# A change to a kernel

A Trainium2 kernel in Tile. Each change is traced through the code before it is run; then its result is given, and at the end why.

## The inputs

From the reference program:

~~~python
D_MODEL = 1024
BATCH = 1
SEQ = 512
DEPTH = 2
N_MIXERS = 2
N_GLA_LAYERS = (DEPTH + 1) // 2
N_SWA_LAYERS = DEPTH // 2
GLA_HEADS = 4
GLA_DK = D_MODEL // 2
GLA_DV = D_MODEL
GLA_HK = GLA_DK // GLA_HEADS
GLA_HV = GLA_DV // GLA_HEADS
GLA_GATE_RANK = 16
GLA_GATE_NORMALIZER = 16.0
GLA_CHUNK = 64
GLA_IN = 2 * GLA_DK + 2 * GLA_DV + GLA_GATE_RANK
SWA_HEAD_DIM = 64
SWA_Q_HEADS = D_MODEL // SWA_HEAD_DIM
SWA_GROUP = 8
SWA_KV_HEADS = SWA_Q_HEADS // SWA_GROUP
SWA_WINDOW = 128
SWA_BLOCK = SWA_WINDOW
SWA_IN = (SWA_Q_HEADS + 2 * SWA_KV_HEADS) * SWA_HEAD_DIM
D_FF = 4 * D_MODEL
NORM_EPS = 1e-6
kernel_name = "hybrid_gla_swa_sink_sqrelu_sandwich"
_drawn_inputs = setup_inputs
def setup_inputs(seed: int = 0) -> dict:
    key = jax.random.key(seed)
    ks = jax.random.split(key, 20)
    def dense(k, shape, fan_in):
        return jax.random.normal(k, shape, jnp.float32) * (fan_in ** -0.5)
    def gain(k, shape):
        return 1.0 + 0.05 * jax.random.normal(k, shape, jnp.float32)
    def bias(k, shape):
        return 0.02 * jax.random.normal(k, shape, jnp.float32)
    return {
        "x": jax.random.normal(ks[0], (BATCH, SEQ, D_MODEL), jnp.float32),
        "ln_mix_pre": gain(ks[1], (DEPTH, D_MODEL)),
        "ln_mix_post": gain(ks[2], (DEPTH, D_MODEL)),
        "ln_mlp_pre": gain(ks[3], (DEPTH, D_MODEL)),
        "ln_mlp_post": gain(ks[4], (DEPTH, D_MODEL)),
        "gla_w_in": dense(ks[5], (N_GLA_LAYERS, D_MODEL, GLA_IN), D_MODEL),
        "gla_w_gate_up": dense(ks[6], (N_GLA_LAYERS, GLA_GATE_RANK, GLA_DK), GLA_GATE_RANK),
        "gla_b_gate_up": bias(ks[7], (N_GLA_LAYERS, GLA_DK)),
        "gla_g_norm": gain(ks[8], (N_GLA_LAYERS, GLA_HV)),
        "gla_w_out": dense(ks[9], (N_GLA_LAYERS, GLA_DV, D_MODEL), GLA_DV),
        "swa_w_in": dense(ks[10], (N_SWA_LAYERS, D_MODEL, SWA_IN), D_MODEL),
        "swa_b_in": bias(ks[11], (N_SWA_LAYERS, SWA_IN)),
        "swa_sinks": 0.5 * jax.random.normal(ks[12], (N_SWA_LAYERS, SWA_Q_HEADS), jnp.float32),
        "swa_w_out": dense(ks[13], (N_SWA_LAYERS, SWA_Q_HEADS * SWA_HEAD_DIM, D_MODEL), SWA_Q_HEADS * SWA_HEAD_DIM),
        "swa_b_out": bias(ks[14], (N_SWA_LAYERS, D_MODEL)),
        "mlp_w_up": dense(ks[15], (DEPTH, D_MODEL, D_FF), D_MODEL),
        "mlp_w_down": dense(ks[16], (DEPTH, D_FF, D_MODEL), D_FF),
    }
def setup_inputs(seed=0):
    import zlib
    import numpy as np
    out = dict(_drawn_inputs(seed))
    spreads = {}
    factors = {'gla_b_gate_up': 8.0, 'swa_sinks': 8.0}
    for name, (base, spread) in spreads.items():
        noise = np.random.default_rng([zlib.crc32(name.encode()), seed]).standard_normal(out[name].shape)
        drawn = base * np.exp(spread * noise) if base else spread * noise
        out[name] = __import__('jax').numpy.asarray(drawn.astype(out[name].dtype))
    for name, factor in factors.items():
        out[name] = (out[name] * factor).astype(out[name].dtype)
    return out
~~~

## The kernel

This version passes the check below. Parts that the changes do not touch are left out, as marked.

~~~python
from contextlib import ExitStack
from itertools import chain, islice
import concourse.bass as bass
import concourse.tile as tile
from concourse import mybir
from concourse._compat import with_exitstack
F32 = mybir.dt.float32
F32R = mybir.dt.float32r
U32 = mybir.dt.uint32
AF = mybir.ActivationFunctionType
ALU = mybir.AluOpType
P = 128
D = 1024
T = 512
NT = T // P
NK = D // P
FF = 4096
NF = FF // P
EPS = 1e-6
HV = 256
NEG = -3.0e38
TAIL = 8
CUTS = (0, 128, 258, 386, 642, 643, 653, 655)
NCONST = CUTS[-1]
NAHEAD = 4
SEVEN = 7
IN_SLOTS = (2, 3, 4, 5)
ROWS = (slice(0, 64), slice(64, 128))
START = "P1 X0a P3 X0b X1 B0 C0 W0 W1 W2 q0 q1 x0a r0 s0a x0b X2 x1a t0a w0a x1b X3 s0b w1a s1a h0a t0b w0b t1a w2a w1b q2 W3 x2a s1b t1b h1a h0b x2b s2a h1b w2b t2a h2a w3a s2b q3 t2b w3b x3a h2b s3a x3b s3b t3a t3b h3a h3b"
ADD, SCALE, TURN, TURN_UP = 7, 11, 9, 7
NOSYNC = mybir.DependencyInfo(mybir.DependencyClass.NoSync, mybir.DependencyReason.DATA)
@with_exitstack
def trunk(ctx: ExitStack, tc: tile.TileContext, x, vecs, g_qk, g_vg, g_lr, g_up, g_out,
          s_qkv, s_sinks, s_out, m_up, m_down, consts, out):
    nc = tc.nc
    act, dve, pe, pool = nc.scalar, nc.vector, nc.tensor, nc.gpsimd
    const = ctx.enter_context(tc.tile_pool(name="const", bufs=1))
    rawp = ctx.enter_context(tc.tile_pool(name="rawp", bufs=4))
    wp = ctx.enter_context(tc.tile_pool(name="wp", bufs=10))
    bcp = ctx.enter_context(tc.tile_pool(name="bcp", bufs=2))
    xp = ctx.enter_context(tc.tile_pool(name="xp", bufs=4))
    sp = ctx.enter_context(tc.tile_pool(name="sp", bufs=25))
    tp = ctx.enter_context(tc.tile_pool(name="tp", bufs=17))
    st = ctx.enter_context(tc.tile_pool(name="st", bufs=48))
    ppool = {n: ctx.enter_context(tc.tile_pool(name="p" + n, bufs=b, space=bass.MemoryType.PSUM))
             for n, b in (("mm", 2), ("ob", 2), ("sc", 2), ("tp", 2))}
    nm = [0]
    def name(s):
        nm[0] += 1
        return f"{s}_{nm[0]}"
    def slot(shape, dt=F32, n="s"):
        return sp.tile(shape, dt, tag="s", name=name(n))
    def half(shape, dt=F32, n="t"):
        return tp.tile(shape, dt, tag="t", name=name(n))
    def small(w, n="st"):
        return st.tile([P, w], F32, tag="st", name=name(n))
    def bank(shape=(P, 512), tag="mm", n=None):
        return ppool[tag].tile(list(shape), F32, tag=tag, name=name(n or tag))
    def tbank(shape=(P, 512), n=None):
        return bank(shape, "tp", n)
    def sbank(shape=(P, 512), n=None):
        return bank(shape, "sc", n)
    def f(ap):
        return ap.bitcast(F32)
    def split(h, l, src):
        act.copy(h, src)
        dve.tensor_sub(l, src, f(h))
    act.preload_act_table_set("natural_log_exp_and_others")
    def bcast(row, v=None):
        if v is None:
            v = bcp.tile([P, D], F32, tag="bc", name=name("bc"))
        nc.sync.dma_start(v, row.partition_broadcast(P))
        return v
    x_t = [xp.tile([P, D], F32, tag="x", name=f"x_{t}") for t in range(NT)]
    def load_x(t):
        nc.sync.dma_start(x_t[t], x[t * P:(t + 1) * P, :])
    cst = const.tile([P, NCONST], F32, name="cst")
    ident, tri_f, att_mask, swa_mask, ones, sbias, gn = (cst[:, a:b] for a, b in zip(CUTS, CUTS[1:]))
    tri = const.tile([P, 130], F32R, name="tri")
    sinks = const.tile([P, 16], F32, name="sinks")
    mhalf = const.tile([P, 2], F32, name="mhalf")
    dve.memset(mhalf, -0.5)
    junk = const.tile([P, 512], F32, name="junk")
    one = const.tile([P, 1], F32, name="one")
    dve.memset(one, 1.0)
    row1 = const.tile([1, P], F32, name="row1")
    dve.memset(row1, 1.0)
    def weight(src, gain=None):
        raw = rawp.tile([P, 1024], F32, tag="raw", name=name("raw"))
        nc.sync.dma_start(raw, src)
        h = wp.tile([P, 1024], F32R, tag="w", name=name("wh"))
        l = wp.tile([P, 1024], F32R, tag="w", name=name("wl"))
        for i in range(2):
            part = slice(i * 512, (i + 1) * 512)
            if gain is None:
                split(h[:, part], l[:, part], raw[:, part])
            else:
                act.activation(h[:, part], raw[:, part], AF.Copy, scale=gain[:, i:i + 1])
                dve.scalar_tensor_tensor(out=l[:, part], in0=raw[:, part], scalar=gain[:, i:i + 1], in1=f(h[:, part]), op0=ALU.mult, op1=ALU.subtract)
        return h, l
    def rsqrt(ss, scale, n=1, base=EPS):
        v, r0, t, r = small(n), small(n), small(n), small(n)
        pool.tensor_scalar(v, ss, scale, base, ALU.mult, ALU.add)
        pool.tensor_tensor(r0, v, mhalf[:, :n], ALU.pow)
        if n == 1:
            pool.tensor_scalar(t, v, r0, r0, ALU.mult, ALU.mult)
        else:
            pool.tensor_mul(t, v, r0)
            pool.tensor_mul(t, t, r0)
        pool.tensor_scalar(t, t, -0.5, 1.5, ALU.mult, ALU.add)
        pool.tensor_mul(r, t, r0)
        return r
    def r_start(v, put=lambda i: None):
        r = small(1)
        put(act.activation(r, v, AF.Ln))
        put(act.activation(r, r, AF.Exp, scale=-0.5))
        return r
    def r_newton(r, v, put=lambda i: None):
        t = small(1)
        put(dve.tensor_scalar(t, v, r, r, ALU.mult, ALU.mult))
        put(dve.tensor_scalar(t, t, -0.5, 1.5, ALU.mult, ALU.add))
        put(dve.tensor_mul(r, t, r))
    newest = [None]
    def mm3(out_ap, lh, ll, rh, rl, first, last):
        pe.matmul(out_ap, lhsT=lh, rhs=rh, start=first, stop=False)
        pe.matmul(out_ap, lhsT=lh, rhs=rl, start=False, stop=False)
        newest[0] = pe.matmul(out_ap, lhsT=ll, rhs=rh, start=False, stop=last)
    def behind(insts, target):
        for i in insts:
            tc.add_manual_dep(i.ins, target.ins.name, NOSYNC, reason="order")
    plan, ticks = {}, [None]
    def later(when, insts):
        if ticks[0] is not None:
            plan.setdefault(when, []).extend(insts)
    def tick():
        if ticks[0] is not None:
            ticks[0] += 1
            behind(plan.pop(ticks[0], []), newest[0])
    def new_hT():
        return [(slot([P, 2, T], F32R, "hTh"), slot([P, 2, T], F32R, "hTl")) for _ in range(NK // 2)]
    class Blocks:
        def __init__(self):
            self.hl, self.f, self.s, self.r2 = {}, {}, {}, {}
        def put(self, t, q, tb):
            th, p = divmod(t, 2)
            cols = slice(p * P, (p + 1) * P)
            if p == 0:
                self.hl[th, q] = slot([P, 4, 256], F32R, "bh"), slot([P, 4, 256], F32R, "bl")
                self.f[th, q] = slot([P, 4, 256], n="bf")
            h, l = self.hl[th, q]
            split(h[:, :, cols], l[:, :, cols], tb)
            act.copy(self.f[th, q][:, :, cols], tb)
        def sums(self):
            a11, a12, a21, a22 = (self.f[i, q] for i in range(2) for q in range(2))
            r = {1: self.hl[0, 0], 2: self.hl[0, 1], 4: self.hl[1, 1]}
            def hl(m, x):
                r[m] = slot([P, 4, 256], F32R, "Sh"), slot([P, 4, 256], F32R, "Sl")
                split(*r[m], x)
            s2 = slot([P, 4, 256], n="S2")
            dve.tensor_add(a22, a21, a22)
            dve.tensor_sub(s2, a22, a11)
            hl(6, s2)
            dve.tensor_sub(a21, a11, a21)
            hl(7, a21)
            hl(5, a22)
            dve.tensor_sub(a12, a12, s2)
            hl(3, a12)
            return r
    def prenorm(t, wpre, hT):
        xt = x_t[t]
        xw = slot([P, D], n=f"xw{t}")
        if isinstance(hT, Blocks):
            for q in range(2):
                part = slice(q * 512, (q + 1) * 512)
                dve.tensor_mul(xw[:, part], xt[:, part], wpre[:, part])
                tb = tbank([P, 4, P])
                for k in range(4):
                    later(4 * t + TURN_UP, [pe.transpose(tb[:, k, :], xw[:, q * 512 + k * P:q * 512 + (k + 1) * P], ident)])
                hT.put(t, q, tb)
            return
        ss, v0 = small(2), small(1)
        for i in range(2):
            part = slice(i * 512, (i + 1) * 512)
            act.activation(junk, xt[:, part], AF.Square, accum_out=ss[:, i:i + 1])
        pool.tensor_scalar(v0, ss[:, 0:1], 1.0 / D, EPS, ALU.mult, ALU.add)
        r = rsqrt(ss[:, 1:2], 1.0 / D, base=v0)
        cols = slice(t * P, (t + 1) * P)
        for q in range(2):
            part = slice(q * 512, (q + 1) * 512)
            later(4 * t + SCALE, [dve.scalar_tensor_tensor(out=xw[:, part], in0=xt[:, part], scalar=r, in1=wpre[:, part], op0=ALU.mult, op1=ALU.mult)])
            tb = tbank([P, 4, P])
            for k in range(4):
                later(4 * t + TURN, [pe.transpose(tb[:, k, :], xw[:, q * 512 + k * P:q * 512 + (k + 1) * P], ident)])
            for kk in range(2):
                h, l = hT[2 * q + kk]
                split(h[:, :, cols], l[:, :, cols], tb[:, 2 * kk:2 * kk + 2, :])
    def square_scale(t, hT):
        ss, v0 = small(2), small(1)
        for i in range(2):
            act.activation(junk, x_t[t][:, i * 512:(i + 1) * 512], AF.Square, accum_out=ss[:, i:i + 1])
        pool.tensor_scalar(v0, ss[:, 0:1], 1.0 / D, EPS, ALU.mult, ALU.add)
        r = rsqrt(ss[:, 1:2], 1.0 / D, base=v0)
        hT.r2[t] = small(1, f"rr{t}")
        pool.tensor_mul(hT.r2[t], r, r)
    class Post:
        def __init__(self, wpost, bias=None, r2=None):
            self.w, self.bias, self.r2 = wpost, bias, r2
            self.fw, self.ss, self.v0 = {}, {}, {}
        def evac(self, t, n, acc):
            part = slice(n * 512, (n + 1) * 512)
            if n == 0:
                self.fw[t] = [half([P, 512], n=f"fw{t}") for _ in range(2)] if self.r2 else slot([P, D], n=f"fw{t}")
                self.ss[t] = small(2)
            fw, ss = self.fw[t], self.ss[t]
            if self.bias is not None:
                fo = half([P, 512])
                dve.tensor_add(fo, acc, self.bias[:, part])
                act.activation(junk, fo, AF.Square, accum_out=ss[:, n:n + 1])
                dve.tensor_mul(fw[:, part], fo, self.w[:, part])
            else:
                r2 = self.r2[t] if self.r2 else None
                act.activation(junk, acc, AF.Square, accum_out=ss[:, n:n + 1], **({"scale": r2} if self.r2 else {}))
                if self.r2:
                    dve.scalar_tensor_tensor(out=fw[n], in0=acc, scalar=r2, in1=self.w[:, part], op0=ALU.mult, op1=ALU.mult)
                else:
                    dve.tensor_mul(fw[:, part], acc, self.w[:, part])
            if n == 0:
                self.v0[t] = small(1)
                pool.tensor_scalar(self.v0[t], ss[:, 0:1], 1.0 / D, EPS, ALU.mult, ALU.add)
        def finish(self, t, dst=None):
            fw, ss = self.fw[t], self.ss[t]
            r = rsqrt(ss[:, 1:2], 1.0 / D, base=self.v0[t])
            for i in range(2):
                part = slice(i * 512, (i + 1) * 512)
                later(4 * t + ADD, [dve.scalar_tensor_tensor(out=x_t[t][:, part], in0=fw[i] if isinstance(fw, list) else fw[:, part], scalar=r, in1=x_t[t][:, part], op0=ALU.mult, op1=ALU.add)])
                if dst is not None:
                    nc.sync.dma_start(dst[t * P:(t + 1) * P, part], x_t[t][:, part])
    def natural(lhs, wd, nk, evac, tail, done=None, pre=None, n0=None, gain=None):
        nh = wd.shape[0]
        for n in range(nh):
            if n == 0 and n0 is not None:
                for t in range(NT):
                    evac(t, n, n0[t])
                continue
            acc = [bank(tag=("sc", "sc", "mm", "mm")[t] if n % 2 else ("mm", "mm", "ob", "ob")[t]) for t in range(NT)]
            tl = tail if n == nh - 1 else 0
            for kp in range((nk - tl) // 2):
                wh, wl = weight(wd[n, kp], gain)
                L = lhs(n, kp)
# ... lines 250 to 265 left out
            for kp in range((nk - tl) // 2, nk // 2):
                items.append((kp, pre[kp] if pre else weight(wd[n, kp], gain), lhs(n, kp)))
            for t in range(NT):
                tcol = slice(t * P, (t + 1) * P)
# ... lines 270 to 279 left out
    def pairs_lhs(tiles):
        return lambda n, kp: [(tiles[kp][0][:, i, :], tiles[kp][1][:, i, :]) for i in range(2)]
    def t_step(acc, w, hT, k, cols):
        if isinstance(hT, Blocks):
            (wh, wl), (h, l) = w, hT.hl[cols.start // 256, k // 4]
            mm3(acc[:, cols], wh[:, k * P:(k + 1) * P], wl[:, k * P:(k + 1) * P], h[:, k % 4], l[:, k % 4], k == 0, k == NK - 1)
            return
        (wh, wl), (h, l) = w, hT[k // 2]
        mm3(acc[:, cols], wh[:, k * P:(k + 1) * P], wl[:, k * P:(k + 1) * P],
            h[:, k % 2, cols], l[:, k % 2, cols], k == 0, k == NK - 1)
    def t_steps(src, hT, evac, n=None):
        w = weight(src)
        acc = bank(n=n)
        for k in range(NK):
            t_step(acc, w, hT, k, slice(0, T))
            if k % 2 and k < NK - 1:
                yield
        evac(acc)
        yield
    def outer_steps(lhs, wd, acc, gain=None):
        for kp in range(NK // 2):
            wh, wl = weight(wd[kp], gain)
            L = lhs(0, kp)
            for i in range(2):
                wc = slice(i * 512, (i + 1) * 512)
                for t in range(NT):
                    tcol = slice(t * P, (t + 1) * P)
                    lh, ll = L[i]
                    mm3(acc[t], lh[:, tcol], ll[:, tcol], wh[:, wc], wl[:, wc], kp + i == 0, 2 * kp + i == NK - 1)
                    if t % 2:
                        yield
    def outer(lhs, wd, evac):
        acc = [bank(tag=g) for g in ("mm", "mm", "ob", "ob")]
        yield from outer_steps(lhs, wd, acc)
        for t in range(NT):
            evac(t, acc[t])
    def t_mm(acc, w, hT, cols):
        for k in range(NK):
            t_step(acc, w, hT, k, cols)
    def t_tile(src, hT, n=None):
        acc = bank(n=n)
        t_mm(acc, weight(src), hT, slice(0, T))
        return acc
# ... lines 323 to 337 left out
    def gla(hT, first, post, done):
# ... lines 339 to 344 left out
        def vproj(hp, tail, pre=None):
            vt = []
            def ev(t, n, acc):
                v = slot([P, 2, 512], F32R, n=f"v{hp}{t}")
                split(v[:, 0, :], v[:, 1, :], acc)
                vt.append(v)
            natural(pairs_lhs(hT), g_vg[hp:hp + 1], NK, ev, tail, pre=pre)
            return vt
        v0 = vproj(0, NK, first)
        wr = rawp.tile([P, NK, P], F32, tag="raw", name=name("raw"))
        nc.sync.dma_start(wr, g_lr)
        wg = wp.tile([P, NK, P], F32R, tag="w", name=name("wg"))
# ... lines 357 to 367 left out
        def logsig(t):
            tcol = slice(t * P, (t + 1) * P)
            z = tbank(n=f"z{t}")
            newest[0] = pe.matmul(z, lhsT=z4[:, tcol], rhs=wz, start=True, stop=True)
            a = half([P, 512], n=f"la{t}")
            act.activation(a, z, AF.Abs)
            act.activation(a, a, AF.Exp, scale=-1.0)
            act.activation(a, a, AF.Ln, bias=one)
            dve.scalar_tensor_tensor(out=a, in0=z, scalar=0.0, in1=a, op0=ALU.min, op1=ALU.subtract)
            hl = slot([P, 2, 512], F32R, n=f"lahl{t}")
            split(hl[:, 0, :], hl[:, 1, :], a)
            la.append(hl)
# ... lines 380 to 415 left out
        def vproj1():
            vt = vts[1] = []
            def ev(t, acc):
                v = slot([P, 2, 512], F32R, n=f"v1{t}")
                split(v[:, 0, :], v[:, 1, :], acc)
                vt.append(v)
            return outer(pairs_lhs(hT), g_vg[1], ev)
# ... lines 423 to 425 left out
            def qev(acc):
                qf = half([P, T], n=f"qf{h}")
                dve.scalar_tensor_tensor(out=qf, in0=acc, scalar=float(P) ** -0.5, in1=e[:, 0], op0=ALU.mult, op1=ALU.mult)
                q2 = slot([P, 2, T], F32R, n=f"q2{h}")
                split(q2[:, 0, :], q2[:, 1, :], qf)
                qks[h] = [q2]
            def kev(acc):
                kf = half([P, T], n=f"kf{h}")
                dve.tensor_mul(kf, acc, e[:, 1])
                k2 = slot([P, 2, T], F32R, n=f"k2{h}")
                split(k2[:, 0, :], k2[:, 1, :], kf)
                qks[h] += [k2, kf, dec]
# ... lines 438 to 440 left out
        def attend(h):
# ... lines 442 to 461 left out
            for p in range(3):
# ... lines 463 to 467 left out
                if p:
                    dve.scalar_tensor_tensor(out=sn, in0=prev, scalar=dec[:, p - 1:p], in1=d, op0=ALU.mult, op1=ALU.add)
                else:
                    act.copy(sn, d)
                shl = half([P, 2, HV], F32R, n=f"S{h}{p}")
# ... lines 473 to 503 left out
                    for c in range(2):
                        ins.append(pe.transpose(tb[:, i, c, :], on[:, i, c * P:(c + 1) * P], ident))
                behind(ins, newest[0])
                bc = slice(2 * b * P, 2 * (b + 1) * P)
                split(oh[:, :, bc].rearrange("p c (a b) -> p c a b", b=P), ol[:, :, bc].rearrange("p c (a b) -> p c a b", b=P), tb.rearrange("p a c b -> p c a b"))
                yield Y[h][7 + b]
        Y, Z = ((1, 1, 1, 1, 1, 1, 1, 1, 1), (2, 2, 1, 2, 1, 1, 0, 1, 1), (2, 1, 2, 1, 2, 3, 1, 2, 1), (3, 3, 1, 1, 1, 1, 0, 1, 2)), (3, 1, 3, 2, 3, 0, 2, 0)
        def pull(fill, n):
            for _ in range(n):
                next(fill, None)
        def along(att, fill):
            for n in att:
                pull(fill, n)
        fill = gproj(0)
        for t in range(NT):
            logsig(t)
            pull(fill, Z[t])
        for h in range(2):
            for q in range(2):
                gates(h, q)
                pull(fill, Z[4 + 2 * h + q])
        pull(fill, 99)
        fill = chain(qk(0), qk(1))
        pull(fill, 8)
        gates(2, 0)
        pull(fill, 1)
        gates(2, 1)
        pull(fill, 1)
        fill = chain(fill, vproj1(), qk(2), gproj(1))
        along(attend(0), fill)
        along(attend(1), fill)
        gates(3, 0)
        gates(3, 1)
        while 2 not in qks or len(qks[2]) < 4:
            pull(fill, 1)
        fill = chain(fill, qk(3))
        along(attend(2), fill)
        pull(fill, 99)
        acc = [bank(tag=g) for g in ("mm", "mm", "ob", "ob")]
        fill = outer_steps(pairs_lhs(oT), g_out[0], acc, gn)
        along(attend(3), islice(fill, 17))
        pull(fill, 99)
        natural(pairs_lhs(oT), g_out, NK, post.evac, TAIL, done, n0=acc, gain=gn)
    def swa(hT, post, done):
        ahead = t_ahead([s_qkv[8], s_qkv[9], s_qkv[0], s_qkv[1]], hT)
        ka, va = ahead[:2]
        kraw = half([P, T])
        dve.tensor_scalar(kraw, ka, sbias[:, 8:9], 0.125, ALU.add, ALU.mult)
        kd = []
        for kv in range(2):
            k2 = slot([P, 2, T], F32R, "kd")
            split(k2[ROWS[kv], 0, :], k2[ROWS[kv], 1, :], kraw[ROWS[kv]])
            dve.tensor_copy(k2[ROWS[1 - kv]], k2[ROWS[kv]])
            kd.append(k2)
        vf = half([P, T])
        dve.tensor_scalar(vf, va, sbias[:, 9:10], None, ALU.add)
        vb = tbank([P, 4, P])
        for b in range(4):
            pe.transpose(vb[:, b, :], vf[:, b * P:(b + 1) * P], ident)
        vz = []
        for kv in range(2):
            for e in range(2):
                v = slot([P, 2, 4, P], F32R)
                pool.memset(f(v)[:, :, :, (1 - e) * 64:(2 - e) * 64], 0.0)
                split(v[:, 0, :, e * 64:(e + 1) * 64], v[:, 1, :, e * 64:(e + 1) * 64], vb[:, :, kv * 64:(kv + 1) * 64])
                vz.append(v)
        oT = [(slot([P, 2, T], F32R, "oh"), slot([P, 2, T], F32R, "ol")) for _ in range(4)]
        qs = {}
        def query(j, qa):
            hl = slot([P, 2, T], F32R, n=f"hl{j}")
            act.activation(hl[:, 0, :], qa, AF.Identity, bias=sbias[:, j:j + 1])
            dve.scalar_tensor_tensor(out=hl[:, 1, :], in0=qa, scalar=sbias[:, j:j + 1], in1=f(hl)[:, 0, :], op0=ALU.add, op1=ALU.subtract)
            q = qs[j] = slot([P, 2, T], F32R, n=f"q{j}")
            for e in range(2):
                for i in range(2):
                    nc.sync.dma_start(f(q)[ROWS[i], e, :], f(hl)[ROWS[e], i, :])
        def queries():
            for j in range(2, 8):
                w = weight(s_qkv[j])
                acc = bank(n=f"T{j}")
                for k in range(NK):
                    t_step(acc, w, hT, k, slice(0, T))
                    if k % 2 and k < NK - 1:
                        yield
                query(j, acc)
                yield
        blocks = [(2 * jp + jj, b) for jp in range(4) for b in range(4) for jj in range(2)]
        ps, pts, obs = {}, {}, {}
        def scores(s):
            j, b = blocks[s]
            k2, q = kd[j // 4], qs[j]
            w = P if b == 0 else 2 * P
            pc = slice(b * P, (b + 1) * P)
            win = slice((b + 1) * P - w, (b + 1) * P)
            sb = sbank([P, 2, w], n=f"sb{j}{b}")
            for e in range(2):
                for i in range(2):
                    newest[0] = pe.matmul(sb[:, e, :], lhsT=q[:, e, pc], rhs=k2[:, i, win], start=i == 0, stop=i == 1)
            p, m = half([P, 2, w + 1], n=f"p{j}{b}"), small(2, f"m{j}{b}")
            sk = sinks[:, 2 * j:2 * j + 2]
            pool.tensor_copy(p[:, :, w:w + 1], sk.rearrange("p (a b) -> p a b", b=1))
            for e in range(2):
                dve.tensor_tensor_reduce(out=p[:, e, :w], in0=sb[:, e, :], in1=swa_mask[:, 2 * P - w:], scale=1.0,
                                         scalar=sk[:, e:e + 1], op0=ALU.add, op1=ALU.max, accum_out=m[:, e:e + 1])
            ps[s] = p, m, w
        def soft(s):
            p, m, w = ps[s]
            j, b = blocks[s]
            n, den = small(2, f"n{j}{b}"), small(2, f"den{j}{b}")
            dve.tensor_scalar(n, m, -1.0, None, ALU.mult)
            for e in range(2):
                act.activation(p[:, e, :], p[:, e, :], AF.Exp, bias=n[:, e:e + 1], accum_out=den[:, e:e + 1])
            dve.reciprocal(den, den)
            act.activation(p[:, 0, :w], p[:, 0, :w], AF.Copy, scale=den[:, 0:1])
            dve.tensor_scalar(p[:, 1, :w], p[:, 1, :w], den[:, 1:2], None, ALU.mult)
        def turn(u, kb):
            b = u % 4
            if b == 0 and kb == 0:
                return
            tb = tbank([P, 2, 2, P], n=f"pT{u}{kb}")
            for jj in range(2):
                for e in range(2):
                    p, _, w = ps[2 * u + jj]
                    c = w - (2 - kb) * P
                    pe.transpose(tb[:, e, jj, :], p[:, e, c:c + P], ident)
            pth, ptl = half([P, 2, 2, P], F32R, n=f"ph{u}{kb}"), half([P, 2, 2, P], F32R, n=f"pl{u}{kb}")
            split(pth, ptl, tb)
            pts[u, kb] = pth, ptl
        def values(u, kb):
            jp, b = divmod(u, 4)
            if b == 0 and kb == 0:
                return
            if b % 2 == 0 and (b == 0 or kb == 0):
                obs[0] = bank([P, 2, 2, P], "ob", n=f"ob{u}")
            ob = obs[0]
            pth, ptl = pts.pop((u, kb))
            for e in range(2):
                v = vz[jp // 2 * 2 + e]
                mm3(ob[:, b % 2], v[:, 0, b - 1 + kb, :], v[:, 1, b - 1 + kb, :], pth[:, e], ptl[:, e], e == 0 and (kb == 0 or b == 0), e == 1 and kb == 1)
            if b % 2 == 1 and kb == 1:
                oh, ol = oT[jp]
                pc = slice((b - 1) * P, (b + 1) * P)
                split(oh[:, :, pc].rearrange("p c (a b) -> p c a b", b=P), ol[:, :, pc].rearrange("p c (a b) -> p c a b", b=P), ob.rearrange("p a c b -> p c a b"))
        for j in range(2):
            query(j, ahead[2 + j])
        fill = queries()
        pieces = (2, 2, 2, 1, 1, 1, 1, 2, 1, 2, 1, 0, 1, 0, 1, 2, 2, 1, 1, 0, 0, 1, 1, 2, 1, 1, 2, 0, 1, 1, 1, 1)
        for s in range(32 + 1 + 6):
            for stage in "fsetv":
                if stage == "s" and s < 32:
                    scores(s)
                if stage == "f" and s < 32:
                    for _ in range(pieces[s]):
                        next(fill, None)
                if stage == "e" and s < 32:
                    soft(s)
                if stage == "t" and 0 <= s - 4 < 32:
                    turn(*divmod(s - 4, 2))
                if stage == "v" and 0 <= s - 6 < 32:
                    values(*divmod(s - 6, 2))
        natural(pairs_lhs(oT), s_out, NK, post.evac, TAIL, done)
    def mlp(layer, hT, post, done):
        a = {}
        def hidden(i):
            g, j = divmod(i, 2)
            if j == 0:
                if g in IN_SLOTS:
                    a[g] = [slot([P, 2, 2, 256], n=f"a{g}") for _ in range(2)]
                else:
                    a[g] = [[half([P, 2, 256], n=f"a{g}") for _ in range(2)] for _ in range(2)]
            return [[a[g][p][:, q, j] if g in IN_SLOTS else a[g][p][q][:, j] for q in range(2)] for p in range(2)]
        def blk(g, p, q):
            return a[g][p][:, q] if g in IN_SLOTS else a[g][p][q]
        def squares(i, p, pieces):
            g, j = divmod(i, 2)
            for v in [a[g][p][:, :, j]] if g in IN_SLOTS else pieces[p]:
                act.activation(v, v, AF.Square)
        fs = [i + NF // 2 * j for i in range(NAHEAD // 2) for j in range(2)]
        def blocks(i):
            lo, hi = (rawp.tile([P, 2, 512], F32, tag="raw", name=name("raw")) for _ in range(2))
            nc.sync.dma_start(lo, m_up[layer, i].rearrange("p (a b) -> p a b", a=2))
            nc.sync.dma_start(hi, m_up[layer, i + NF // 2].rearrange("p (a b) -> p a b", a=2))
            b11, b21, b12, b22 = lo[:, 0], lo[:, 1], hi[:, 0], hi[:, 1]
            tt = slot([P, 2, 512], n=f"tt{i}")
            dve.tensor_sub(tt[:, 1], b22, b12)
            dve.tensor_sub(b12, b12, b11)
            dve.tensor_sub(tt[:, 0], b22, b12)
            return lo, hi, tt
        early = []
        accs = t_ahead([m_up[layer, i] for i in fs], hT, lambda: early.extend(blocks(NAHEAD // 2 + i) for i in range(2)))
        for i, acc in enumerate(accs):
            if i % 2 == 0:
                pieces = hidden(i // 2)
            for q in range(2):
                act.activation(pieces[i % 2][q], acc[:, q * 256:(q + 1) * 256], AF.Relu)
            squares(i // 2, i % 2, pieces)
        S = hT.sums()
        def operands(lo, hi, tt):
            def parts(src):
                n = src.shape[1] if len(src.shape) == 3 else 1
                h, l = (wp.tile([P, n, 512], F32R, tag="w", name=name("w")) for _ in range(2))
                split(h, l, src if n > 1 else src.rearrange("p (a b) -> p a b", a=1))
                return [(h[:, k], l[:, k]) for k in range(n)]
            w = {}
            w[1], w[2] = parts(lo)
            w[6], w[7] = parts(tt)
            w[5], w[3] = parts(hi)
            dve.tensor_sub(lo[:, 1], lo[:, 1], tt[:, 0])
            w[4], = parts(lo[:, 1])
            return w
        def pair(i, b):
            w = operands(*b)
            A, B, C = bank((P, 256), ("mm", "tp")[i // 2 % 2], f"A{i}"), bank((P, 256), "ob", f"B{i}"), bank((P, 256), "sc", f"C{i}")
            for m, acc in ((1, A), (2, B), (6, A), (7, C), (5, A), (3, A), (4, C)):
                (wh, wl), (h, l) = w[m], S[m]
                for k in range(4):
                    kc = slice(k * P, (k + 1) * P)
                    fresh = m in (1, 2, 7)
                    first, last = fresh and k == 0, k == 3
                    pe.matmul(acc, lhsT=wh[:, kc], rhs=h[:, k], start=first, stop=False, skip_group_check=not fresh)
                    pe.matmul(acc, lhsT=wh[:, kc], rhs=l[:, k], start=False, stop=False, skip_group_check=not fresh)
                    pe.matmul(acc, lhsT=wl[:, kc], rhs=h[:, k], start=False, stop=last, skip_group_check=not fresh)
                if m == 1:
                    pieces = hidden(i)
                    (a0l, a0h), (a1l, a1h) = pieces
                    act.copy(a0l, A)
                elif m == 2:
                    dve.tensor_add(a0l, a0l, B)
                elif m == 6:
                    act.copy(a0h, A)
                elif m == 5:
                    act.copy(a1h, A)
                    dve.tensor_add(a1h, a1h, C)
                elif m == 3:
                    act.activation(a1l, A, AF.Relu)
                    act.activation(a1h, a1h, AF.Relu)
                    squares(i, 1, pieces)
                elif m == 4:
                    dve.tensor_add(a0h, a0h, C)
                    for v in a0l, a0h:
                        act.activation(v, v, AF.Relu)
                    squares(i, 0, pieces)
                yield
        rest = iter(range(NAHEAD // 2 + 2, NF // 2))
        ready = [pair(i, b) for i, b in enumerate(early, NAHEAD // 2)]
        def begin():
            i = next(rest, None)
            if i is not None:
                ready.append(pair(i, blocks(i)))
        live, steps = [ready.pop(0)], 0
        begin()
        while live or ready:
            for g in list(live):
                if next(g, 0) == 0:
                    live.remove(g)
                    if ready:
                        live.append(ready.pop(0))
                        next(live[-1])
                        begin()
            steps += 1
            if steps == 4:
                live.append(ready.pop(0))
                begin()
        down(layer, blk, post, done)
    def down(layer, blk, post, done):
        def source(g, p, n):
            return m_down[layer, n, 2 * g + p]
        def parts(v):
            h, l = (wp.tile([P, 1024], F32R, tag="w", name=name("w")) for _ in range(2))
            split(h, l, v)
            return h, l
        def unit(v):
            hl = slot([P, 2, 2, 256], F32R, "u")
            split(hl[:, 0], hl[:, 1], v)
            return hl[:, 0], hl[:, 1]
        def product(acc, u, w, t, first, last, cont=False):
            (ah, al), (wh, wl) = u, w
            tc_ = slice(t * P, (t + 1) * P)
            for j in range(2):
                wc = slice(j * 512, (j + 1) * 512)
                kw = {"skip_group_check": cont}
                pe.matmul(acc, lhsT=ah[:, j, tc_], rhs=wh[:, wc], start=first and j == 0, stop=False, **kw)
                pe.matmul(acc, lhsT=ah[:, j, tc_], rhs=wl[:, wc], start=False, stop=False, **kw)
                newest[0] = pe.matmul(acc, lhsT=al[:, j, tc_], rhs=wh[:, wc], start=False, stop=last and j == 1, **kw)
        sums = {m: slot([P, 2, 512], n=f"sum{m}") for m in (1, 5, 3, 6)}
        B, C, E = [tbank() for _ in range(2)], [bank(tag="ob") for _ in range(2)], [sbank() for _ in range(2)]
        def seven(gs, first, last):
            v, r5 = {}, {}
            for g in gs:
                v[g] = [rawp.tile([P, 1024], F32, tag="raw", name=name("raw")) if g < gs[2] else slot([P, 1024], n="raw") for _ in range(2)]
                for p in range(2):
                    nc.sync.dma_start(v[g][p], source(g, p, 0))
            def phase(m, p, act_blk, acc, start, stop, after=None, cont=False):
                w, u = {}, {}
                for g in gs:
                    w[g] = parts(v[g][p])
                    if after:
                        after(g)
                    u[g] = unit(act_blk(g))
                for t in range(2):
                    for g in gs:
                        product(acc[t], u[g], w[g], t, start and g == gs[0], stop and g == gs[-1], cont)
            def collect(m, acc):
                for t in range(2):
                    if first:
                        act.copy(sums[m][:, t], acc[t])
                    else:
                        dve.tensor_add(sums[m][:, t], sums[m][:, t], acc[t])
            def add(p, q, n):
                return lambda g: pool.dma_start(v[g][p], source(g, q, n), accum_op=ALU.add)
            A = [bank() for _ in range(2)]
            phase(1, 0, lambda g: blk(g, 0, 0), A, True, True, add(0, 0, 1))
            collect(1, A)
            phase(2, 1, lambda g: blk(g, 1, 0), B, first, last, lambda g: nc.sync.dma_start(v[g][1], source(g, 1, 1)))
            for g in gs:
                a11, a12, a21, a22 = blk(g, 0, 0), blk(g, 1, 0), blk(g, 0, 1), blk(g, 1, 1)
                x = r5[g] = slot([P, 2, 256], n=f"r5{g}")
                dve.tensor_sub(x, a22, a21)
                dve.tensor_sub(a21, a11, a21)
                dve.scalar_tensor_tensor(out=a11, in0=x, scalar=-1.0, in1=a11, op0=ALU.mult, op1=ALU.subtract)
                dve.scalar_tensor_tensor(out=a12, in0=a11, scalar=-1.0, in1=a12, op0=ALU.mult, op1=ALU.subtract)
            A = [bank() for _ in range(2)]
            phase(5, 0, lambda g: r5[g], A, True, True, add(0, 1, 1))
            collect(5, A)
            phase(3, 1, lambda g: blk(g, 1, 0), A, False, True, add(1, 0, 1), True)
            collect(3, A)
            A = [bank() for _ in range(2)]
            phase(6, 0, lambda g: blk(g, 0, 0), A, True, True, add(0, 1, 0))
            collect(6, A)
            phase(7, 1, lambda g: blk(g, 0, 1), C, first, last)
            phase(4, 0, lambda g: blk(g, 1, 1), E, first, last)
        seven((0, 1, 2), True, False)
        seven(tuple(range(3, SEVEN)), False, True)
        dve.tensor_add(sums[6], sums[1], sums[6])
        dve.tensor_add(sums[3], sums[3], sums[6])
        for t in range(2):
            dve.tensor_add(sums[6][:, t], sums[6][:, t], C[t])
        dve.tensor_add(sums[5], sums[5], sums[6])
        N = [bank(tag="ob") for _ in range(2)] + [bank() for _ in range(2)]
        acc = [B + E, N]
        for t in range(2):
            dve.tensor_add(B[t], B[t], sums[1][:, t])
        for t in range(2):
            dve.tensor_add(E[t], E[t], sums[6][:, t])
        for t in range(2):
            act.activation(N[t], sums[3][:, t], AF.Copy, scale=-1.0)
            act.activation(N[2 + t], sums[5][:, t], AF.Copy, scale=-1.0)
        def load(g, p, n):
            raw = rawp.tile([P, 1024], F32, tag="raw", name=name("raw"))
            nc.sync.dma_start(raw, source(g, p, n))
            return parts(raw)
        G = NF // 4
        for g in range(SEVEN, G):
            u, w = {}, {}
            for n in range(2):
                for p in range(2):
                    w[p, n] = load(g, p, n)
                    if n == 0:
                        for q in range(2):
                            u[p, q] = unit(blk(g, p, q))
                if g < G - 1:
                    for q in range(2):
                        for p in range(2):
                            for t in range(2):
                                product(acc[n][2 * q + t], u[p, q], w[p, n], t, False, False, True)
        ticks[0] = 0
        for t in range(NT):
            for n in range(2):
                for p in range(2):
                    product(acc[n][t], u[p, t // 2], w[p, n], t % 2, False, p == 1, True)
                    tick()
                post.evac(t, n, acc[n][t])
            done(t)
    warm = half([P, 512], F32R)
    dve.memset(f(warm), 0.0)
    wu = tbank()
    hT = new_hT()
    wrow = slot([1, D])
    nc.sync.dma_start(wrow, vecs[0, 0])
    wb = [sbank() for _ in range(2)]
    first, raws, xws, rs, tbs, last = [], {}, {}, {}, {}, {}
    def put(i):
        e = i.ins.engine
        if e in last:
            behind([i], last[e])
        last[e] = i
    def put_split(h, l, src):
        put(act.copy(h, src))
        put(dve.tensor_sub(l, src, f(h)))
    def square(i, n, a, b, acc):
        if i == act:
            put(act.activation(junk[:, :b - a], x_t[n][:, a:b], AF.Square, accum_out=acc))
        else:
            put(dve.tensor_tensor_reduce(out=junk2[:, :b - a], in0=x_t[n][:, a:b], in1=x_t[n][:, a:b], scale=1.0, scalar=0.0,
                                         op0=ALU.mult, op1=ALU.add, accum_out=acc))
    junk2 = half([P, 512])
    for step in START.split():
        what, n, c = step[0], int(step[1]), step[2:]
        hh = "ab".find(c or "a")
        part, cols = slice(hh * 512, (hh + 1) * 512), slice(n * P, (n + 1) * P)
        if what == "X" and c:
# ... lines 905 to 915 left out
        if what == "W":
            raws[n] = rawp.tile([P, 1024], F32, tag="raw", name=name("raw"))
            nc.sync.dma_start(raws[n], g_vg[0, n])
            first.append([wp.tile([P, 1024], F32R, tag="w", name=name("w")) for _ in range(2)])
# ... lines 920 to 955 left out
    for layer in range(2):
        nxt = Blocks()
        wpost, wpre = bcast(vecs[layer, 1]), bcast(vecs[layer, 2])
        post = Post(wpost, bcast(vecs[0, 4], slot([P, D])) if layer else None)
        def mid(t, post=post, wpre=wpre, nxt=nxt):
            post.finish(t)
            prenorm(t, wpre, nxt)
        swa(hT, post, mid) if layer else gla(hT, first, post, mid)
        hT = nxt
        nxt = new_hT()
# ... lines 966 to 969 left out
        if layer == 0:
            wpre = bcast(vecs[1, 0])
            def end(t, post=post, wpre=wpre, nxt=nxt):
                post.finish(t)
                prenorm(t, wpre, nxt)
        else:
            def end(t, post=post):
                post.finish(t, out)
        mlp(layer, hT, post, end)
        hT = nxt
def kernel(**inputs):
# ... lines 981 to 984 left out
    def tlay(w):
        n = w.shape[1] // P
        return np.ascontiguousarray(w.reshape(NK, P, n, P).transpose(2, 1, 0, 3)).reshape(n, P, NK * P)
    def nlay(w):
        k, n = w.shape
        return np.ascontiguousarray(w.reshape(k // 256, 2, P, n // 512, 512).transpose(3, 0, 2, 1, 4)).reshape(n // 512, k // 256, P, 1024)
# ... lines 991 to 1031 left out
    for n, v in ins.items():
        v = np.ascontiguousarray(v)
        arrays[f"in_{n}_dram"] = v
        args.append(nc.dram_tensor(f"in_{n}_dram", v.shape, mybir.dt.from_np(v.dtype), kind="ExternalInput").ap())
    args.append(nc.dram_tensor("out_0_dram", (T, D), F32, kind="ExternalOutput").ap())
    with tile.TileContext(nc) as tc:
        trunk(tc, *args)
    r = run_bass_kernel_spmd(nc, [arrays], core_ids=[0])
    return r.results[0]["out_0_dram"].reshape(1, T, D)
~~~

## The check

Each version is built for the chip and then run in the instruction-level simulator with its race detector on. The run must end, and the outputs must be finite and agree with the reference within bounds. A version can fail by a data race, a semaphore race, a deadlock, NaN or inf, wrong values, a read of memory that it has not written, or a refusal by the build. The simulator fills memory that was never written with NaN and refuses most reads of bytes that still belong to an earlier tile. Tile gives a tile its slot at its first write; tiles of one tag take their slots in the order in which the code first writes them, while other ready work may be reordered; a deadlock over slots is found when the kernel is built. The race detector takes semaphore waits and drains, with what follows from them, as order. Queue order serves between TensorE's matmuls and transposes, except in the row-tile case below; on another engine it does not order a compute instruction's write after an earlier compute instruction's read, whatever the distance. It also counts as data races, when nothing orders them, two engines on one PSUM bank and 32-partition quadrant, reads included; two matmuls from different row tiles of one tiling mode into one bank and quadrant; and two Pool instructions in which different Q7 cores both read or both write the same 16 partitions, the cores being counted from each operand's start partition. A wait on an engine's compute instruction covers its earlier compute instructions. Most reads of SBUF or PSUM bytes last written under another tensor's name are refused, padding included.

## Change 1, to the kernel above

~~~diff
--- before.py
+++ after.py
@@ -40,7 +40,7 @@
     bcp = ctx.enter_context(tc.tile_pool(name="bcp", bufs=2))
     xp = ctx.enter_context(tc.tile_pool(name="xp", bufs=4))
     sp = ctx.enter_context(tc.tile_pool(name="sp", bufs=25))
-    tp = ctx.enter_context(tc.tile_pool(name="tp", bufs=17))
+    tp = ctx.enter_context(tc.tile_pool(name="tp", bufs=18))
     st = ctx.enter_context(tc.tile_pool(name="st", bufs=48))
     ppool = {n: ctx.enter_context(tc.tile_pool(name="p" + n, bufs=b, space=bass.MemoryType.PSUM))
              for n, b in (("mm", 2), ("ob", 2), ("sc", 2), ("tp", 2))}
~~~

### Trace

1. The diff has one hunk. It alters `tp = ctx.enter_context(tc.tile_pool(name="tp", bufs=17))` to `bufs=18`. It touches pool `tp`, tag `"t"`, which holds every tile made by `half`. No shape, index, PSUM bank, tag or instruction changes.

2. Operand legality: no instruction or operand is new, so no engine or memory rule gains a case. The PSUM pools stay at 2+2+2+2 = 8 banks, the full 8 banks of a partition.

3. Could one more slot create a race or a stale read? The 18th first write of tag `"t"` now takes a fresh slot, where before it waited for the release of an earlier tile. Later tiles still wait for the release of an earlier tile whose slot they take. Those waits still come from Tile, which depends each release on all accessors of the old tile. In `scores`, for example, `pool.tensor_copy(p[:, :, w:w + 1], sk...)` is the first write of `p`. `dve.tensor_tensor_reduce(out=p[:, e, :w]...)` fills the rest before `act.activation(p[:, e, :]...)` reads it. With w = 128 (b = 0) the written range is 129 columns per e, and with w = 256 it is 257. All of it is written under the tile's own name, so reuse distance does not matter there.

4. Could one more slot create a deadlock? The allocation order within the tag is unchanged. The extra slot gives the allocations one more slot to take and takes none away, and the manual `behind` edges name the same instructions. No cycle arises from that.

5. Space is the remaining question. The largest tile of tag `"t"` sets the slot size. `[P, 512]`, `[P, 2, HV]` and `[P, 2, 2, P]` are 2048 bytes each. `half([P, 2, w + 1])` with w = 256 is 2·257·4 = 2056 bytes. Padded to 32 bytes per partition, that is 2080. The pool goes from 17·2080 = 35360 to 18·2080 = 37440.

6. The other pools, in bytes per partition:
   - `const`: `cst` 655·4 = 2620, padded to 2624; `tri` 520, padded to 544; `sinks` 64; `mhalf` 32; `junk` 2048; `one` 32; `row1` 512. The sum is 5856.
   - `rawp`: 4·4096 = 16384.
   - `wp`: 10·4096 = 40960.
   - `bcp`: 2·4096 = 8192.
   - `xp`: 4·4096 = 16384.
   - `sp`: 25·4096 = 102400; its shapes `[P, 2, T]`, `[P, D]`, `[P, 4, 256]` and `[P, 2, 2, 256]` are all 4096.
   - `st`: 48·32 = 1536 for widths up to 8.

   Without `tp` the sum is 5856 + 16384 + 40960 + 8192 + 16384 + 102400 + 1536 = 191712.

7. Before the change the total is 191712 + 35360 = 227072. After it the total is 191712 + 37440 = 229152. The Trainium skill (SBUF — State Buffer) gives 224 KiB = 229376 active bytes per partition, and about 208 KiB = 212992 after the 16 KiB SWDGE descriptor scratch.

8. The old total already exceeds 212992, yet that version builds. So the scratch reserved here must be smaller than 16 KiB, at most 229376 − 227072 = 2304 bytes. The line that would set it is in the left-out part of `kernel`, so its value is not guessed. After the change only 229376 − 229152 = 224 bytes remain for the scratch and anything else.

9. Is some scratch needed at all? `pool.dma_start(v[g][p], source(g, q, n), accum_op=ALU.add)` is issued from GpSimd. The Trainium skill (DMA: Bandwidth & Descriptors) says such DMAs are SWDGE and that their descriptor rings live in an SBUF carveout. An accumulating DMA is SWDGE only. A first `seven` call issues these for g = 0, 1, 2 with two p values, each over 128 partitions. One 128-partition transfer takes 288 descriptors of 16 bytes, 4608 bytes in all. Spread over the two groups of 16 partitions, that is 144 bytes per partition for a single DMA. A ring for several such DMAs does not fit in 224 bytes, and any reserve of 256 bytes or more already overflows.

10. Correction on exactness: if padding were absent, `const` would be 5776 and `tp` 18·2056 = 37008, while `st` would stay at 1536. The total would be 228640, leaving 736 bytes. The padding is documented for SBUF tiles, so the padded sum is the better one. Even the unpadded sum leaves less than a 2 KiB scratch.

11. Weighing: ordering, slot reuse and deadlock all close in favour of the kernel, and the only live fault is space. The added 2080 bytes take nearly all of the at most 2304 bytes left, and the SWDGE carveout must also come out of those. The forecast is that the build refuses the `tp` growth for lack of SBUF. The unseen scratch setting is the main doubt.

Verdict before the run: the build refuses it (chance of passing: 13 in 100).

### Result

The version was refused by the build.

~~~text
ValueError: Not enough space for pool "st" with 1.5 kb per partition, max_allocated=0 in MemoryType.SB. There was 0.5625 kb per partition left
  Pool allocated at kernel.py:44
  line 1038, in kernel: trunk(tc, *args)
~~~

## Trying a fix

Steps 5 to 11 found the shortage: `bufs=18` adds 2080 bytes to `tp`. The message places it at pool `st`: 48 slots of 32 bytes are its 1.5 kb, 1536 bytes, while 0.5625 kb, 576 bytes, remain. A repair must free 960 bytes; `junk`, used in the printed code only as a discarded output, can give 1024.

~~~diff
--- before.py
+++ after.py
@@ -81,5 +81,5 @@
     mhalf = const.tile([P, 2], F32, name="mhalf")
     dve.memset(mhalf, -0.5)
-    junk = const.tile([P, 512], F32, name="junk")
+    junk = const.tile([P, 512], mybir.dt.bfloat16, name="junk")
     one = const.tile([P, 1], F32, name="one")
     dve.memset(one, 1.0)
~~~

`junk` falls from 2048 to 1024 bytes, so 576 + 1024 = 1600 bytes face the 1536 of `st`, with 64 to spare. All 18 `tp` slots and all 48 `st` slots stay. The Trainium skill (ScalarE activation tables) says that the accumulator adds fp32 results, so the sums of squares should not be rounded. The risks are a left-out use that needs four-byte elements, and a simulator that rounds before it sums. Chance of passing: 84 in 100.

The patched version passed the check.

The run confirms that 1024 freed bytes cover the 960 that were missing, and that neither risk of the forecast broke the check; it does not show the order of rounding and summing. The patch cures the fault for the check, which ran in the simulator and not on a chip. It keeps all 18 slots of `tp` and gives up the fp32 width of `junk`, an output that the printed lines never read; whether a left-out line reads it is not shown. It leaves 64 bytes spare.

## Why change 1 failed

All SBUF pools open at the same time must together fit in what the builder offers per partition. The refusal itself shows that rule, and the 224 KiB size comes from the Trainium skill's page on SBUF. Before the change, the smaller `tp` pool protected these lines: the pools fitted with 1120 bytes to spare, less than one more slot of tag `"t"` takes. Pool `st` did not grow; it is the last SBUF pool opened, so the shortage shows there.

On a chip. The build refuses this version, so no program exists and nothing reaches a chip.

The trace in hindsight. Steps 5 to 8 decided it, and their totals 227072 and 229152 recount correctly. Step 8's bound of 2304 bytes holds. The pools before `st` count to 227616 bytes, so with the space reported left, 1184 bytes of the 224 KiB are not accounted for by the printed tiles, more than the 224 that step 8 leaves after the change. What holds them is not printed. Step 9 rested on a guess about the size of the descriptor ring, and step 8 placed the setting in left-out lines of `kernel`; the message confirms neither. Steps 3 and 4, on races and deadlock with 18 slots, were not tested by the first run, because the build stopped earlier. The patched version keeps the 18 slots and passed, which agrees with both.

To carry over. When a pool's `bufs` grows in a nearly full SBUF, add up every pool in padded bytes, with the slot sized by the tag's widest tile, and leave room below 224 KiB for what the builder withholds.
